# A change to a kernel

A Trainium2 kernel in Tile for eight cores. Each change is traced through the code before it is run; then its result is given, and at the end why.

## The inputs

From the reference program:

~~~python
D_MODEL = 1024
BATCH = 1
SEQ = 256
DEPTH = 1
CHUNK = 64
N_META = 16
Q_BLOCK = 128
ROPE_THETA = 10000.0
NORM_EPS = 1e-6
NEG_INF = -1e30
FOX_HEADS = 8
FOX_HEAD_DIM = 64
DSA_HEADS = 8
Q_RANK = 256
KV_RANK = 128
QK_NOPE_DIM = 64
QK_ROPE_DIM = 32
V_HEAD_DIM = 64
IDX_HEADS = 4
IDX_HEAD_DIM = 64
IDX_ROPE_DIM = 32
IDX_TOPK_MAX = 256
N_EXPERTS = 32
TOP_K = 4
D_EXPERT = D_MODEL
SWIGLU_ALPHA = 1.702
SWIGLU_LIMIT = 7.0
EXPERT_BLOCK = 128
FOX_WIDTH = FOX_HEADS * FOX_HEAD_DIM
DSA_WIDTH = DSA_HEADS * V_HEAD_DIM
IN_SPLITS = (FOX_WIDTH, FOX_WIDTH, FOX_WIDTH, FOX_HEADS, Q_RANK, KV_RANK, QK_ROPE_DIM, IDX_HEAD_DIM, IDX_HEADS, D_MODEL, D_MODEL)
D_IN = sum(IN_SPLITS)
kernel_name = 'hybrid_fox_dsa_moe_meta_layer'
_drawn_inputs = setup_float32
def setup_float32(seed: int = 0) -> dict:
    key = jax.random.key(0)
    ks = jax.random.split(key, 24)
    f32 = jnp.float32
    L = DEPTH
    def nrm(k, shape, scale):
        return jax.random.normal(k, shape, f32) * scale
    def gain(k, shape):
        return 1.0 + 0.02 * jax.random.normal(k, shape, f32)
    return {
        'x': nrm(ks[0], (BATCH, SEQ, D_MODEL), 1.0),
        'meta_tokens': nrm(ks[1], (N_META, D_MODEL), 1.0),
        'norm_mix_g': gain(ks[2], (L, D_MODEL)),
        'w_in': nrm(ks[3], (L, D_MODEL, D_IN), D_MODEL ** -0.5),
        'b_forget': nrm(ks[4], (L, FOX_HEADS), 0.1),
        'q_norm_g': gain(ks[5], (L, Q_RANK)),
        'w_uq': nrm(ks[6], (L, Q_RANK, DSA_HEADS * (QK_NOPE_DIM + QK_ROPE_DIM)), Q_RANK ** -0.5),
        'kv_norm_g': gain(ks[7], (L, KV_RANK)),
        'w_uk': nrm(ks[8], (L, DSA_HEADS, QK_NOPE_DIM, KV_RANK), KV_RANK ** -0.5),
        'w_uv': nrm(ks[9], (L, DSA_HEADS, KV_RANK, V_HEAD_DIM), KV_RANK ** -0.5),
        'w_qidx': nrm(ks[10], (L, Q_RANK, IDX_HEADS * IDX_HEAD_DIM), Q_RANK ** -0.5),
        'kidx_ln_g': gain(ks[11], (L, IDX_HEAD_DIM)),
        'kidx_ln_b': nrm(ks[12], (L, IDX_HEAD_DIM), 0.02),
        'w_branch_a': nrm(ks[13], (L, FOX_WIDTH, D_MODEL), FOX_WIDTH ** -0.5),
        'w_branch_b': nrm(ks[14], (L, DSA_WIDTH, D_MODEL), DSA_WIDTH ** -0.5),
        'w_out': nrm(ks[15], (L, D_MODEL, D_MODEL), D_MODEL ** -0.5),
        'norm_ffn_g': gain(ks[16], (L, D_MODEL)),
        'w_router': nrm(ks[17], (L, D_MODEL, N_EXPERTS), D_MODEL ** -0.5),
        'b_router': nrm(ks[18], (L, N_EXPERTS), 0.01),
        'w_gate_up': nrm(ks[19], (L, N_EXPERTS, D_MODEL, 2 * D_EXPERT), D_MODEL ** -0.5),
        'b_gate_up': nrm(ks[20], (L, N_EXPERTS, 2 * D_EXPERT), 0.01),
        'w_down': nrm(ks[21], (L, N_EXPERTS, D_EXPERT, D_MODEL), D_EXPERT ** -0.5),
        'b_down': nrm(ks[22], (L, N_EXPERTS, D_MODEL), 0.01),
        'norm_final_g': gain(ks[23], (D_MODEL,)),
    }
def setup_float32(seed=0):
    import zlib
    import numpy as np
    out = dict(_drawn_inputs(seed))
    spreads = {}
    factors = {'kv_norm_g': 3.241, 'b_gate_up': 8.0, 'b_down': 8.0, 'norm_final_g': 2.904}
    for name, (base, spread) in spreads.items():
        noise = np.random.default_rng([zlib.crc32(name.encode()), seed]).standard_normal(out[name].shape)
        drawn = base * np.exp(spread * noise) if base else spread * noise
        out[name] = jnp.asarray(drawn.astype(out[name].dtype))
    for name, factor in factors.items():
        out[name] = (out[name] * factor).astype(out[name].dtype)
    return out
def setup_inputs():
    return {k: jnp.asarray(v).astype(jnp.bfloat16) for k, v in setup_float32(0).items()}
~~~

## The kernel

This version passes the check below. Parts that the changes do not touch are left out, as marked.

~~~python
import numpy as np
import ml_dtypes
import concourse.bass as bass
from concourse import mybir
F32 = mybir.dt.float32
F16 = mybir.dt.float16
BF16 = mybir.dt.bfloat16
ALU = mybir.AluOpType
ACT = mybir.ActivationFunctionType
AX = mybir.AxisListType
GROUPS = [list(range(8))]
EPS = 1e-6
NEG = -1e30
CAP = 64
def input_shard_spec():
    ax = ("core_a", "core_b", "hbm")
    return {
        "w_gate_up": (None, ax, None, None),
        "b_gate_up": (None, ax, None),
        "w_down": (None, ax, None, None),
        "w_branch_a": (None, None, ax),
        "w_branch_b": (None, None, ax),
        "w_out": (None, ax, None),
    }
def _tables():
# ... lines 26 to 40 left out
    adm_own = np.tile(np.where(adm[own], 0.0, NEG).astype(np.float32), (1, 4, 1))
    return rope_all, qtab, adm_own
def kernel(tc, ins, outs):
    nc = tc.nc
    V, S, G, PE, SY = nc.vector, nc.scalar, nc.gpsimd, nc.tensor, nc.sync
# ... lines 46 to 56 left out
    c_f32 = nc.inline_tensor(np.concatenate([i128, o128, rmat, np.tile(np.arange(64, dtype=np.float32), (128, 1)),
# ... lines 58 to 63 left out
    for e in range(4):
        for q in range(4):
            e16[4 * e + q, e // 2, q, e % 2] = 1.0
    c_e16 = nc.inline_tensor(e16.reshape(16, -1).astype(bf), name="c_e16")
    x, meta, w_in = ins["x"][0], ins["meta_tokens"], ins["w_in"][0]
    with tc.tile_pool(name="big", bufs=1) as big, tc.psum_pool(name="ps", bufs=8) as pp:
        size = {F32: 4, F16: 2, BF16: 2}
        class Mem:
            def __init__(self, total):
                self.small, self.gaps, self.live, self.pre = 0, [(4096, total)], {}, {}
            def tile(self, shape, dt, name, top=False):
                if name in self.pre:
                    return self.pre.pop(name)
                n = size[dt]
                for d in shape[1:]:
                    n *= d
                n = (n + 31) // 32 * 32
                if n <= 64 and not top:
                    self.small += n
                    assert self.small <= 4096
                    return big.tile(shape, dt, name=name, offset=self.small - n)
                fits = [g for g in self.gaps if g[1] - g[0] >= n]
                assert fits, (name, n, self.gaps, sorted((v, k) for k, v in self.live.items()))
                g = max(fits) if top else min(fits)
                self.gaps.remove(g)
                off = g[1] - n if top else g[0]
                rest = (g[0], off) if top else (off + n, g[1])
                if rest[1] > rest[0]:
                    self.gaps.append(rest)
                assert name not in self.live, name
                self.live[name] = (off, off + n)
                return big.tile(shape, dt, name=name, offset=off)
            def free(self, names):
                for nm in names.split():
                    if nm not in self.live:
                        continue
                    self.gaps.append(self.live.pop(nm))
                self.gaps.sort()
                out = []
                for g in self.gaps:
                    if out and out[-1][1] == g[0]:
                        out[-1] = (out[-1][0], g[1])
                    else:
                        out.append(g)
                self.gaps = out
        mem = Mem(212800)
        pre = {n: mem.tile(sh, dt, n) for n, sh, dt in (
# ... lines 111 to 114 left out
        pre.update({n: mem.tile(sh, dt, n, top=True) for n, sh, dt in (
            ("gu0", [128, 4, 8, 512], BF16), ("gu1", [128, 4, 8, 512], BF16), ("dn0", [128, 8, 1024], BF16),
            ("dn1", [128, 8, 1024], BF16), ("oall", [64, 8, 256], F16), ("oball", [128, 2, 512], F16), ("rcm", [128, 2, 1024], F16))})
        mem.pre = pre
        def ps(shape, dt=F32):
            return pp.tile(shape, dt, name="ps", tag="ps")
        def load(name, shape, dt, src, eng=None):
            t = mem.tile(shape, dt, name=name)
            (eng or SY).dma_start(out=t[:], in_=src)
            return t
        x01 = mem.tile([128, 2, 1024], BF16, name="x01")
        xom = mem.tile([64, 1024], BF16, name="xom")
        cb = load("cb", [128, 256], BF16, c_b16[:, :], S)
        idb, cneg = cb[:, 0:128], cb[:, 128:256]
        for j in range(2):
            SY.dma_start(out=xom[32 + 16 * j:48 + 16 * j, :], in_=x[bass.ds(pid * 16 + 128 * j, 16), :])
            S.dma_start(out=xom[16 * j:16 * j + 16, :], in_=meta[:, :])
        for j in range(2):
            SY.dma_start(out=x01[:, j, :], in_=x[128 * j:128 * j + 128, :])
        gain = mem.tile([18, 128], BF16, name="gain")
        for r, nm in ((0, "norm_mix_g"), (8, "norm_ffn_g"), (16, "q_norm_g")):
# ... lines 136 to 142 left out
        ch = load("ch", [128, 576], F16, c_f16[:, :])
        idh, trih, trii, onesh = ch[:, 0:128], ch[:, 128:256], ch[:, 256:384], ch[:, 384:512]
        selt = ch[:, 512:576].rearrange("p (j c) -> p j c", j=2)
        klg = load("klg", [128, 64], BF16, ins["kidx_ln_g"][0:1, :].to_broadcast([128, 64]), G)
# ... lines 147 to 153 left out
        w_f = mem.tile([128, 8, 193], BF16, name="w_f")
        for i in range(3):
            SY.dma_start(out=w_f[:, :, 64 * i:64 * i + 64], in_=wv[:, :, bass.ds(pid * 64 + 512 * i, 64)])
        SY.dma_start(out=w_f[:, :, 192:193], in_=wv[:, :, bass.ds(pid + 1536, 1)])
        w_uk = load("w_uk", [64, 8, 128], BF16, ins["w_uk"][0].rearrange("h n r -> n h r"))
        w_g = mem.tile([128, 8, 256], BF16, name="w_g")
        SY.dma_start(out=w_g[:, :, 0:128], in_=wv[:, :, bass.ds(pid * 128 + 2028, 128)])
        SY.dma_start(out=w_g[:, :, 128:256], in_=wv[:, :, bass.ds(pid * 128 + 3052, 128)])
        w_uv = load("w_uv", [128, 8, 64], BF16, ins["w_uv"][0].rearrange("h r v -> r h v"))
        wa = load("wa", [64, 8, 128], BF16, ins["w_branch_a"][0].rearrange("(h n) d -> n h d", h=8))
# ... lines 164 to 166 left out
        brt = load("brt", [32, 32], BF16, ins["b_router"][0:1, :].to_broadcast([32, 32]))
        gu_t, dn_t = [], {}
        wgu = ins["w_gate_up"][0]
        wdn = ins["w_down"][0]
        flow = []
        def chunk(out, in_):
            d = SY.dma_start(out=out, in_=in_).ins
            if len(flow) >= 4:
                tc.add_manual_dep(d, flow[-4].name, mybir.DependencyInfo(mybir.DependencyClass.Sync, mybir.DependencyReason.DATA),
                                  reason="bounded weight prefetch")
            flow.append(d)
        def load_gu(e):
            t = mem.tile([128, 4, 8, 512], BF16, name="gu%d" % e, top=True)
            v = wgu[e].rearrange("(k p) (h q f) -> p q k h f", p=128, h=2, q=4)
            for q in range(4):
                for k in (0, 4):
                    for h in range(2):
                        chunk(t[:, q, k:k + 4, 256 * h:256 * h + 256], v[:, q, k:k + 4, h, :])
            gu_t.append(t)
        def load_dn(e):
            t = mem.tile([128, 8, 1024], BF16, name="dn%d" % e, top=True)
            v = wdn[e].rearrange("(k p) f -> p k f", p=128)
            for k in range(8):
                chunk(t[:, k, :], v[:, k, :])
                dn_t[e, k] = t[:, k, :]
        def load_dn23(t):
            v = t[:].rearrange("p q k f -> p (q k f)").rearrange("p (k i d) -> p k i d", k=8, i=2)
            for k in range(8):
                for i in range(2):
                    chunk(v[:, k, i, :], wdn[2 + i].rearrange("(k p) f -> p k f", p=128)[:, k, :])
                    dn_t[2 + i, k] = v[:, k, i, :]
        load_gu(0)
        load_gu(1)
        gfin = mem.tile([128, 256], BF16, name="gfin")
        for g in range(4):
            SY.dma_start(out=gfin[32 * g:32 * g + 32, :], in_=ins["norm_final_g"][256 * g:256 * g + 256].unsqueeze(0).to_broadcast([32, 256]))
        bdn = load("bdn", [32, 1024], BF16, ins["b_down"][0])
        bgu = mem.tile([16, 2, 256], BF16, name="bgu")
        for e in range(4):
            SY.dma_start(out=bgu[4 * e:4 * e + 4], in_=ins["b_gate_up"][0][e].rearrange("(h q f) -> q h f", h=2, q=4))
        e16t = load("e16t", [16, 2, 4, 128], BF16, c_e16[:, :].rearrange("p (a b c) -> p a b c", a=2, b=4))
        load_dn(0)
        load_dn(1)
        pw = mem.tile([128, 8], F32, name="pw")
        V.memset(pw[:], -0.5)
        def rsqrt(out, in_, parts, n):
            G.tensor_tensor(out=out, in0=in_, in1=pw[:parts, :n], op=ALU.pow)
        with tc.manual_schedule(engines={mybir.EngineType.PE}):
            with tc.high_priority():
                pgn = ps([128, 18], BF16)
                PE.transpose(out=pgn[:], in_=gain[:], identity=idb[:18, :18])
                gmf = mem.tile([128, 8], F32, name="gmf")
                V.tensor_copy(out=gmf[:], in_=pgn[:, 0:8])
                gffn = mem.tile([128, 8], BF16, name="gffn")
                V.tensor_copy(out=gffn[:], in_=pgn[:, 8:16])
                qng = mem.tile([128, 2], BF16, name="qng")
                V.tensor_copy(out=qng[:], in_=pgn[:, 16:18])
                xoh = mem.tile([128, 8, 32], F16, name="xoh")
                xol = mem.tile([128, 8, 32], F16, name="xol")
                xoT = mem.tile([128, 8, 32], F32, name="xoT")
                xof = mem.tile([128, 8, 32], F32, name="xof")
                xT = mem.tile([128, 8, 272], BF16, name="xT")
# ... lines 229 to 233 left out
                V.tensor_tensor(out=xol[:], in0=xof[:], in1=xoh[:], op=ALU.subtract)
                S.copy(out=xT[:, :, 0:16], in_=pt[:, :, 0:16])
                for j in range(2):
                    p = ps([128, 8, 128], BF16)
                    for k in range(8):
                        PE.transpose(out=p[:, k, :], in_=x01[:, j, 128 * k:128 * k + 128], identity=idb)
                    if j:
                        V.tensor_copy(out=xT[:, :, 144:272], in_=p[:])
                    else:
                        S.copy(out=xT[:, :, 16:144], in_=p[:])
                last_x = S.copy(out=xoT[:], in_=pt[:, :, 32:64])
            sq = mem.tile([128, 1024], BF16, name="sq")
            ssx = mem.tile([128, 3], F32, name="ssx")
            V.memset(ssx[:], 1024.0)
            with tc.issue_after(last_x.ins):
                for j in range(2):
                    S.activation(out=sq[:], in_=x01[:, j, :], func=ACT.Square, accum_out=ssx[:, j:j + 1])
                S.activation(out=sq[:64], in_=xom[:], func=ACT.Square, accum_out=ssx[:64, 2:3])
            vx = mem.tile([128, 3], F32, name="vx")
            rx = mem.tile([128, 3], F32, name="rx")
            ex_ = mem.tile([128, 3], F32, name="ex_")
            eo = mem.tile([128, 1], F32, name="eo")
            V.memset(eo[:], 0.0)
            def x_scales():
                G.tensor_scalar(out=vx[:], in0=ssx[:], scalar1=1.0 / 1024, scalar2=EPS, op0=ALU.mult, op1=ALU.add)
                G.tensor_scalar(out=ex_[:], in0=vx[:], scalar1=EPS, scalar2=None, op0=ALU.mult)
                G.tensor_scalar(out=eo[32:64], in0=ex_[32:64, 2:3], scalar1=256.0, scalar2=None, op0=ALU.mult)
                rsqrt(rx[:], vx[:], 128, 3)
            x_scales()
            mem.free("x01 xom xof sq")
            with tc.high_priority():
                ki_f = mem.tile([128, 8, 64], F32, name="ki_f")
                ki_s = mem.tile([128, 8, 1], F32, name="ki_s")
                ki_h = mem.tile([128, 8, 64], F16, name="ki_h")
                ki_l = mem.tile([128, 8, 64], F16, name="ki_l")
                V.tensor_tensor(out=ki_f[:], in0=w_s[:, :, 416:480], in1=gmf[:].unsqueeze(2).to_broadcast([128, 8, 64]), op=ALU.mult)
                V.tensor_reduce(out=ki_s[:], in_=ki_f[:], axis=AX.X, op=ALU.add)
                V.scalar_tensor_tensor(out=ki_f[:], in0=ki_s[:].to_broadcast([128, 8, 64]), scalar=-1.0 / 64, in1=ki_f[:], op0=ALU.mult, op1=ALU.add)
                V.tensor_copy(out=ki_h[:], in_=ki_f[:])
                last_fold = V.tensor_tensor(out=ki_l[:], in0=ki_f[:], in1=ki_h[:], op=ALU.subtract)
            A1 = mem.tile([128, 3, 64], F32, name="A1")
            A2 = mem.tile([128, 3, 32], F32, name="A2")
            A3 = mem.tile([128, 3, 64], F32, name="A3")
            A4 = mem.tile([128, 3, 32], F32, name="A4")
            def rows3(ap, n):
                return ap.unsqueeze(1).to_broadcast([128, 3, n])
            for dst, tmp, v in ((A1, A2, klg), (A3, A4, klb)):
# ... lines 281 to 285 left out
            w_qr = mem.tile([128, 2, 256], BF16, name="w_qr")
# ... lines 287 to 290 left out
            w_qs = mem.tile([128, 2, 256], BF16, name="w_qs")
# ... lines 292 to 296 left out
            with tc.high_priority():
# ... lines 298 to 306 left out
                cqf = mem.tile([128, 2, 32], F32, name="cqf")
                cqh = mem.tile([128, 2, 32], F16, name="cqh")
                cql = mem.tile([128, 2, 32], F16, name="cql")
# ... lines 310 to 312 left out
                sqc = mem.tile([128, 2, 32], F32, name="sqc")
# ... lines 314 to 320 left out
                qiT = mem.tile([64, 4, 32], F32, name="qiT")
                qiS = mem.tile([64, 4, 32], F32, name="qiS")
# ... lines 323 to 332 left out
            with tc.issue_after(last_fold.ins):
                wfh = mem.tile([128, 8, 193], F16, name="wfh")
                for k in range(8):
                    V.tensor_scalar(out=wfh[:, k, :], in0=w_f[:, k, :], scalar1=gmf[:, k:k + 1], scalar2=None, op0=ALU.mult)
                w_ck = mem.tile([128, 8, 160], F16, name="w_ck")
# ... lines 338 to 343 left out
            vfox = mem.tile([128, 3, 64], F16, name="vfox")
            V.tensor_tensor(out=vfox[:], in0=pvf[:, :, 0:64], in1=rx[:].unsqueeze(2).to_broadcast([128, 3, 64]), op=ALU.mult)
            zf = mem.tile([128, 3], F32, name="zf")
# ... lines 347 to 352 left out
            with tc.high_priority():
                sqk = mem.tile([128, 128], F32, name="sqk")
                st = mem.tile([128, 2, 3], F32, name="st")
                for j in range(3):
                    S.activation(out=sqk[:, 0:64], in_=pki[:, j, :], func=ACT.Square, accum_out=st[:, 0, j:j + 1])
                kro = mem.tile([128, 3, 64], F32, name="kro")
                ktm = mem.tile([128, 3, 32], F32, name="ktm")
# ... lines 360 to 363 left out
                rr = mem.tile([128, 2, 3], F32, name="rr")
# ... lines 365 to 371 left out
                kiT = mem.tile([64, 272], F32, name="kiT")
                S.copy(out=kiT[:, 0:144], in_=pkT[:, 0:144])
                V.tensor_copy(out=kiT[:, 144:272], in_=pkT[:, 144:272])
                iwq = mem.tile([32, 4], F32, name="iwq")
                S.copy(out=iwq[:], in_=piw[:])
                dw = mem.tile([32, 4, 32], F32, name="dw")
# ... lines 378 to 381 left out
                sqr = mem.tile([128, 4, 32], F32, name="sqr")
# ... lines 383 to 386 left out
                iw = mem.tile([128, 1], F32, name="iw")
                V.tensor_copy(out=iw[:], in_=pw_[:, 0:1])
                fq = mem.tile([128, 1], F32, name="fq")
                V.tensor_scalar(out=fq[:], in0=pw_[:, 1:2], scalar1=1.0 / 256, scalar2=None, op0=ALU.mult)
                rsqrt(fq[:], fq[:], 128, 1)
                nfq = mem.tile([128, 1], F32, name="nfq")
# ... lines 393 to 395 left out
                rl = mem.tile([128, 272], F32, name="rl")
# ... lines 397 to 399 left out
                wf = mem.tile([128, 272], F32, name="wf")
                V.tensor_tensor(out=wf[:], in0=pis[:], in1=admt[:], op=ALU.add)
            with tc.high_priority():
                m8 = mem.tile([128, 8], F32, name="m8")
# ... lines 404 to 406 left out
                sb = mem.tile([128, 272], F32, name="sb")
# ... lines 408 to 410 left out
            for j, n, c0 in tiles:
                dg = mem.tile([128, 128], F32, name="dg%d" % j)
                G.tensor_tensor(out=dg[:n, :n], in0=idf[:n, :n], in1=rx[:n, j:j + 1].to_broadcast([n, n]), op=ALU.mult)
                PE.matmul(out=prb[:, c0:c0 + n], lhsT=onesf[:n, :], rhs=dg[:n, :n], start=True, stop=True)
            rb = mem.tile([128, 272], F32, name="rb")
            S.copy(out=rb[:], in_=prb[:])
            za = mem.tile([128, 3], F32, name="za")
# ... lines 418 to 420 left out
            nlf = mem.tile([128, 3], F32, name="nlf")
            V.scalar_tensor_tensor(out=nlf[:], in0=zf[:], scalar=0.0, in1=za[:], op0=ALU.min, op1=ALU.subtract)
            nlh = mem.tile([128, 2, 3], F16, name="nlh")
# ... lines 424 to 427 left out
            qfT = mem.tile([64, 256], F16, name="qfT")
            kfT = mem.tile([64, 272], F16, name="kfT")
# ... lines 430 to 437 left out
            qrA = mem.tile([32, 8, 32], F32, name="qrA")
            qrB = mem.tile([32, 8, 32], F32, name="qrB")
            qrT = mem.tile([32, 8, 32], F16, name="qrT")
# ... lines 441 to 447 left out
            qn = mem.tile([64, 8, 32], F16, name="qn")
# ... lines 449 to 452 left out
            qlat = mem.tile([128, 8, 32], F16, name="qlat")
# ... lines 454 to 458 left out
            wgh = mem.tile([128, 8, 256], F16, name="wgh")
# ... lines 460 to 462 left out
            for b in range(2):
# ... lines 464 to 466 left out
                z = mem.tile([128, 256], F32, name="gz%d" % b)
                V.tensor_tensor(out=z[:], in0=p[:], in1=rb[:, 16:272], op=ALU.mult)
                g = mem.tile([128, 256], F16, name="sga" if b == 0 else "sgb")
# ... lines 470 to 472 left out
            for j in range(3):
                S.activation(out=sqk[:], in_=pck[:, j, 0:128], func=ACT.Square, accum_out=st[:, 1, j:j + 1])
            V.scalar_tensor_tensor(out=rr[:, 1, :], in0=st[:, 1, :], scalar=1.0 / 128, in1=ex_[:], op0=ALU.mult, op1=ALU.add)
            rsqrt(rr[:, 1, :], rr[:, 1, :], 128, 3)
            ckn = mem.tile([128, 3, 128], F16, name="ckn")
            for j in range(3):
                V.scalar_tensor_tensor(out=ckn[:, j, :], in0=pck[:, j, 0:128], scalar=rr[:, 1, j:j + 1], in1=kvg[:], op0=ALU.mult, op1=ALU.mult)
            kra = mem.tile([128, 3, 32], F32, name="kra")
            krb = mem.tile([128, 3, 32], F32, name="krb")
            krn = mem.tile([128, 3, 32], F16, name="krn")
            krs = mem.tile([128, 3, 32], F32, name="krs")
            S.copy(out=krs[:], in_=pck[:, :, 128:160])
            G.tensor_tensor(out=kra[:], in0=krs[:], in1=ropea[:, :, 0, :], op=ALU.mult)
            G.tensor_tensor(out=krb[:, :, 0:16], in0=krs[:, :, 16:32], in1=ropea[:, :, 1, 0:16], op=ALU.mult)
            G.tensor_tensor(out=krb[:, :, 16:32], in0=krs[:, :, 0:16], in1=ropea[:, :, 1, 16:32], op=ALU.mult)
            G.tensor_tensor(out=kra[:], in0=kra[:], in1=krb[:], op=ALU.add)
            G.tensor_tensor(out=krn[:], in0=kra[:], in1=rx[:].unsqueeze(2).to_broadcast([128, 3, 32]), op=ALU.mult)
            fT = mem.tile([128, 3, 256], F16, name="fT")
            zfx = mem.tile([128, 2], F32, name="zfx")
            nl3 = mem.tile([128, 2, 3, 128], F16, name="nl3")
            G.tensor_copy(out=nl3[:], in_=nlh[:].unsqueeze(3).to_broadcast([128, 2, 3, 128]))
            for a in range(2):
                nk = 144 + 128 * a
                p = ps([128, nk])
                PE.matmul(out=p[:], lhsT=qfT[:, 128 * a:128 * a + 128], rhs=kfT[:, :nk], start=True, stop=False, skip_group_check=True)
                for i in range(2):
                    lb = [nl3[:, i, j, :] for j in range(3)]
                    PE.matmul(out=p[:, 0:16], lhsT=lb[2][:16], rhs=trii[:16, 0:16], start=False, stop=False, skip_group_check=True)
                    PE.matmul(out=p[:, 16:144], lhsT=lb[2][:16], rhs=onesh[:16, :], start=False, stop=False, skip_group_check=True)
                    PE.matmul(out=p[:, 16:144], lhsT=lb[0], rhs=trii, start=False, stop=False, skip_group_check=True)
                    if a:
                        PE.matmul(out=p[:, 144:272], lhsT=lb[2][:16], rhs=onesh[:16, :], start=False, stop=False, skip_group_check=True)
                        PE.matmul(out=p[:, 144:272], lhsT=lb[0], rhs=onesh, start=False, stop=False, skip_group_check=True)
                        PE.matmul(out=p[:, 144:272], lhsT=lb[1], rhs=trii, start=False, stop=False, skip_group_check=True)
                PE.matmul(out=p[:, 16 + 128 * a:nk], lhsT=idb, rhs=cneg, start=False, stop=True, skip_group_check=True)
                mnf = mem.tile([128, 1], F32, name="mnf%d" % a)
                V.tensor_reduce(out=mnf[:], in_=p[:], axis=AX.X, op=ALU.max)
                V.tensor_scalar(out=mnf[:], in0=mnf[:], scalar1=-1.0, scalar2=None, op0=ALU.mult)
                prf = mem.tile([128, nk], F16, name="prf%d" % a)
# ... lines 512 to 525 left out
            oa = mem.tile([64, 256], F16, name="oa")
            S.copy(out=oa[:], in_=poa[:])
            oall = mem.tile([64, 8, 256], F16, name="oall")
            with tc.collective(replica_groups=GROUPS, shared_outs=[oall[:]], sems=1) as cc:
                cc.remote_dma_broadcast_einops(oall[:], oa[:], remote_sem=cc.sems[0], repeat="R p f -> S p R f")
                cc.wait_inc(cc.sems[0], 16, acquire=[oall[:]])
            ckT = mem.tile([128, 272], F16, name="ckT")
            krT = mem.tile([32, 272], F16, name="krT")
            pc = ps([128, 272], F16)
            pk = ps([32, 272], F16)
            for j, n, c0 in tiles:
                PE.transpose(out=pc[:, c0:c0 + n], in_=ckn[:n, j, :], identity=idh[:n, :n])
                PE.transpose(out=pk[:, c0:c0 + n], in_=krn[:n, j, :], identity=idh[:n, :n])
            S.copy(out=ckT[:], in_=pc[:])
            S.copy(out=krT[:], in_=pk[:])
            with tc.high_priority():
                pT = mem.tile([128, 3, 256], F16, name="pT")
                sc = 96 ** -0.5
                for a in range(2):
                    p = ps([128, 272])
                    PE.matmul(out=p[:], lhsT=qlat[:, 4 * a:4 * a + 4, :].rearrange("p h c -> p (h c)"), rhs=ckT[:], start=True, stop=False)
                    PE.matmul(out=p[:], lhsT=qrT[:, 4 * a:4 * a + 4, :].rearrange("p h c -> p (h c)"), rhs=krT[:], start=False, stop=True)
                    sneg = mem.tile([128, 272], F32, name="sneg%d" % a)
                    mn = mem.tile([128, 1], F32, name="mn%d" % a)
                    V.tensor_tensor_reduce(out=sneg[:], in0=p[:], in1=sb[:], scale=-sc, scalar=3e38, op0=ALU.add, op1=ALU.min, accum_out=mn[:])
                    V.tensor_tensor(out=mn[:], in0=mn[:], in1=fq[:], op=ALU.mult)
                    pr = mem.tile([128, 272], F16, name="pr%d" % a)
                    z = mem.tile([128, 1], F32, name="z%d" % a)
# ... lines 554 to 559 left out
                    V.tensor_copy(out=pT[:, 0:2, 128 * a:128 * a + 128], in_=pt[:, 0:2, :])
                    S.copy(out=pT[:16, 2, 128 * a:128 * a + 128], in_=pt[:16, 2, :])
                olT = mem.tile([128, 8, 32], F16, name="olT")
                for a in range(2):
                    pol = ps([128, 128])
                    for i, (j, n, c0) in enumerate(tiles):
                        PE.matmul(out=pol[:], lhsT=ckn[:n, j, :], rhs=pT[:n, j, 128 * a:128 * a + 128], start=(i == 0), stop=(i == 2))
                    S.copy(out=olT[:, 4 * a:4 * a + 4, :].rearrange("p h c -> p (h c)"), in_=pol[:])
                pob = ps([32, 8, 64])
                for h in range(8):
                    PE.matmul(out=pob[:, h, :], lhsT=olT[:, h, :], rhs=w_uv[:, h, :], start=True, stop=True)
                ob = mem.tile([32, 512], F16, name="ob")
                S.copy(out=ob[:], in_=pob[:].rearrange("p h c -> p (h c)"))
            pA = ps([128, 256])
            for h in range(8):
                PE.matmul(out=pA[:], lhsT=wa[:, h, :], rhs=oall[:, h, :], start=(h == 0), stop=(h == 7))
            mA = mem.tile([128, 256], F32, name="mA")
# ... lines 577 to 580 left out
        oball = mem.tile([128, 2, 512], F16, name="oball")
        with tc.collective(replica_groups=GROUPS, shared_outs=[oball[:]], sems=1) as cc:
            cc.remote_dma_broadcast_einops(oball[:], ob[:], remote_sem=cc.sems[0], repeat="R (j q) f -> S (R q) j f", sizes={"q": 16, "j": 2})
            cc.wait_inc(cc.sems[0], 16, acquire=[oball[:]])
# ... lines 585 to 587 left out
        obT = mem.tile([128, 4, 256], F16, name="obT")
        ptb = [ps([128, 2, 2, 128], F16) for _ in range(2)]
        ob4 = oball[:].rearrange("p j (f k) -> p j f k", k=4)
        for k in range(4):
            for j in range(2):
                PE.transpose(out=ptb[k // 2][:, k % 2, j, :], in_=ob4[:, j, :, k], identity=idh)
            if k == 1:
                S.copy(out=obT[:, 0:2, :], in_=ptb[0][:].rearrange("p k j t -> p k (j t)"))
        V.tensor_copy(out=obT[:, 2:4, :], in_=ptb[1][:].rearrange("p k j t -> p k (j t)"))
        pB = ps([128, 256])
        for k in range(4):
            PE.matmul(out=pB[:], lhsT=wb[:, k, :], rhs=obT[:, k, :], start=(k == 0), stop=(k == 3))
        mB = mem.tile([128, 256], F32, name="mB")
        V.tensor_tensor(out=mB[:], in0=pB[:], in1=sg[1][:], op=ALU.mult)
        mg = mem.tile([128, 256], F16, name="mg")
        V.tensor_tensor(out=mg[:], in0=mA[:], in1=mB[:], op=ALU.add)
        mo = mem.tile([128, 2, 1024], F16, name="mo")
        for j in range(2):
            for d in range(2):
                p = ps([128, 512])
                PE.matmul(out=p[:], lhsT=mg[:, 128 * j:128 * j + 128], rhs=wo[:, 512 * d:512 * d + 512], start=True, stop=True)
                if d:
                    S.copy(out=mo[:, j, 512 * d:512 * d + 512], in_=p[:])
                else:
                    V.tensor_copy(out=mo[:, j, 512 * d:512 * d + 512], in_=p[:])
        rcm = mem.tile([128, 2, 1024], F16, name="rcm")
        with tc.collective(replica_groups=GROUPS, shared_outs=[rcm[:]], sems=1) as cc:
            cc.remote_dma_broadcast_einops(rcm[:], mo[:], remote_sem=cc.sems[0], rearrange="R (S q) j f -> S (R q) j f", sizes={"q": 16})
            cc.wait_inc(cc.sems[0], 16, acquire=[rcm[:]])
# ... lines 617 to 621 left out
        h2 = mem.tile([128, 8, 32], F32, name="h2")
        V.tensor_tensor(out=h2[:], in0=pM[:], in1=xoT[:], op=ALU.add)
        mem.free("wo xoT rcm")
        sqh = mem.tile([128, 8, 32], F32, name="sqh")
        S.activation(out=sqh[:], in_=h2[:], func=ACT.Square)
        hn = mem.tile([128, 8, 32], F32, name="hn")
        V.tensor_tensor(out=hn[:], in0=h2[:], in1=gffn[:].unsqueeze(2).to_broadcast([128, 8, 32]), op=ALU.mult)
        hnh = mem.tile([128, 8, 32], F16, name="hnh")
        hnl = mem.tile([128, 8, 32], F16, name="hnl")
        V.tensor_copy(out=hnh[:], in_=hn[:])
        V.tensor_tensor(out=hnl[:], in0=hn[:], in1=hnh[:], op=ALU.subtract)
# ... lines 633 to 635 left out
        rh = mem.tile([32, 1], F32, name="rh")
        V.tensor_scalar(out=rh[:], in0=pS[:], scalar1=1.0 / 1024, scalar2=EPS, op0=ALU.mult, op1=ALU.add)
        rsqrt(rh[:], rh[:], 32, 1)
        pL = ps([32, 32])
        for k in range(8):
            PE.matmul(out=pL[:], lhsT=hnh[:, k, :], rhs=wr[:, k, :], start=(k == 0), stop=False)
        for k in range(8):
            PE.matmul(out=pL[:], lhsT=hnl[:, k, :], rhs=wr[:, k, :], start=False, stop=(k == 7))
        lg = mem.tile([32, 32], F32, name="lg")
        V.scalar_tensor_tensor(out=lg[:], in0=pL[:], scalar=rh[:], in1=brt[:], op0=ALU.mult, op1=ALU.add)
        t8 = mem.tile([32, 8], F32, name="t8")
        V.max(out=t8[:], in_=lg[:])
        t4 = mem.tile([32, 8], F32, name="t4")
        V.memset(t4[:], 3e38)
        V.tensor_copy(out=t4[:, 0:4], in_=t8[:, 0:4])
        lr = mem.tile([32, 32], F32, name="lr")
        V.match_replace(out=lr[:], in_to_replace=t4[:], in_values=lg[:], imm_value=-3e38)
        nm = mem.tile([32, 1], F32, name="nm")
        V.tensor_scalar(out=nm[:], in0=t8[:, 0:1], scalar1=-1.0, scalar2=None, op0=ALU.mult)
        ex = mem.tile([32, 32], F32, name="ex")
        S.activation(out=ex[:], in_=lg[:], func=ACT.Exp, bias=nm[:], scale=1.0)
        gx = mem.tile([32, 32], F32, name="gx")
        zg = mem.tile([32, 1], F32, name="zg")
        V.scalar_tensor_tensor(out=gx[:], in0=lr[:], scalar=-2e38, in1=ex[:], op0=ALU.is_lt, op1=ALU.mult, accum_out=zg[:])
        V.reciprocal(out=zg[:], in_=zg[:])
        hx = mem.tile([32, 1056], F16, name="hx")
        V.tensor_scalar(out=hx[:, 1024:1056], in0=gx[:], scalar1=zg[:], scalar2=None, op0=ALU.mult)
# ... lines 663 to 665 left out
        S.activation(out=hx[:, 0:512], in_=pt[:, 0:512], func=ACT.Copy, scale=rh[:])
        V.tensor_scalar(out=hx[:, 512:1024], in0=pt[:, 512:1024], scalar1=rh[:], scalar2=None, op0=ALU.mult)
        mem.free("hn sqh")
        hall = mem.tile([128, 2, 1056], F16, name="hall")
        with tc.collective(replica_groups=GROUPS, shared_outs=[hall[:]], sems=1) as cc:
            cc.remote_dma_broadcast_einops(hall[:], hx[:], remote_sem=cc.sems[0], repeat="R (j q) f -> S (R q) j f", sizes={"q": 16, "j": 2})
            cc.wait_inc(cc.sems[0], 16, acquire=[hall[:]])
        pG = ps([32, 32], F16)
        PE.transpose(out=pG[:], in_=hx[:, 1024:1056], identity=idh[:32, :32])
        gTt = mem.tile([32, 32], F16, name="gTt")
        V.tensor_copy(out=gTt[:], in_=pG[:])
        pF = ps([128, 256])
        def residual():
            for g in range(4):
                o = pF[32 * g:32 * g + 32, :]
                PE.matmul(out=o, lhsT=gTt[:], rhs=bdn[:, 256 * g:256 * g + 256], start=True, stop=False, skip_group_check=True)
                for i in range(2):
                    PE.matmul(out=o[:, 128 * i:128 * i + 128], lhsT=h2[:, 2 * g + i, :], rhs=idf, start=False, stop=False, skip_group_check=True)
        g4 = mem.tile([128, 2, 4], F32, name="g4")
        V.tensor_copy(out=g4[:], in_=hall[:, :, bass.ds(pid * 4 + 1024, 4)])
        se = mem.tile([128, 2, 4], F16, name="se")
        V.tensor_scalar(out=se[:], in0=g4[:], scalar1=0.0, scalar2=None, op0=ALU.is_gt)
        g4h = mem.tile([128, 2, 4], F32, name="g4h")
        G.tensor_scalar(out=g4h[:], in0=g4[:], scalar1=0.5, scalar2=None, op0=ALU.mult)
        pk4 = ps([128, 2, 4])
        PE.matmul(out=pk4[:, 0, :], lhsT=trih, rhs=se[:, 0, :], start=True, stop=True)
        PE.matmul(out=pk4[:, 1, :], lhsT=onesh, rhs=se[:, 0, :], start=True, stop=False)
        PE.matmul(out=pk4[:, 1, :], lhsT=trih, rhs=se[:, 1, :], start=False, stop=True)
        slot = mem.tile([128, 2, 4], F32, name="slot")
        V.tensor_scalar(out=slot[:], in0=se[:], scalar1=-4096.0, scalar2=4096.0, op0=ALU.mult, op1=ALU.add)
        V.tensor_tensor(out=slot[:], in0=pk4[:], in1=slot[:], op=ALU.add)
        disp = mem.tile([128, 2, 4, 64], F16, name="disp")
        dgt = mem.tile([128, 2, 4, 64], F16, name="dgt")
        xg = mem.tile([128, 2, 8, 128], F16, name="xg")
        dT = mem.tile([128, 2, 256], F16, name="dT")
        ysl = mem.tile([128, 2, 1024], F16, name="ysl")
        ysum = mem.tile([128, 2, 1024], F16, name="ysum")
        mt = {(n, i): mem.tile([128, 256], F16, n + str(i)) for n in ("gg", "tt", "ll", "aa") for i in range(2)}
        macT = mem.tile([128, 2, 8, 128], F16, name="macT")
        def spread():
            for b in range(2):
                for j in range(2):
                    e2 = slice(2 * b, 2 * b + 2)
                    V.tensor_tensor(out=disp[:, j, e2], in0=iot.unsqueeze(1).to_broadcast([128, 2, 64]),
                                    in1=slot[:, j, e2].unsqueeze(2).to_broadcast([128, 2, 64]), op=ALU.is_equal)
            for j in range(2):
                G.tensor_tensor(out=dgt[:, j], in0=disp[:, j], in1=g4h[:, j, :].unsqueeze(2).to_broadcast([128, 4, 64]), op=ALU.mult)
        def gather(b):
            for h in range(2):
                p = ps([128, 4, 128])
                for i in range(4):
                    k = 4 * h + i
                    for j in range(2):
                        PE.matmul(out=p[:, i, :], lhsT=hall[:, j, 128 * k:128 * k + 128],
                                  rhs=disp[:, j, 2 * b:2 * b + 2, :].rearrange("p e s -> p (e s)"), start=(j == 0), stop=(j == 1))
                if h:
                    S.copy(out=xg[:, b, 4:8, :], in_=p[:])
                else:
                    V.tensor_copy(out=xg[:, b, 0:4, :], in_=p[:])
        def gates_t():
            for b in range(2):
                p = ps([128, 256], F16)
                for j in range(2):
                    PE.transpose(out=p[:, 128 * j:128 * j + 128], in_=dgt[:, j, 2 * b:2 * b + 2, :].rearrange("p e s -> p (e s)"), identity=idh)
                S.copy(out=dT[:, b, :], in_=p[:])
        def bias(b, q):
            p = ps([128, 2, 256])
            PE.matmul(out=p[:].rearrange("p h f -> p (h f)"), lhsT=e16t[:, b, q, :], rhs=bgu[:].rearrange("p h f -> p (h f)"),
                      start=True, stop=False, skip_group_check=True)
            return p
        def gate_up(b, q, p=None):
            p = p or bias(b, q)
            for k in range(8):
                for i in range(2):
                    PE.matmul(out=p[64 * i:64 * i + 64], lhsT=xg[:, b, k, 64 * i:64 * i + 64], rhs=gu_t[2 * b + i][:, q, k, :].rearrange("p (h f) -> p h f", h=2),
                              start=False, stop=(k == 7), skip_group_check=True)
            gg, tt, ll, aa = (mt[n, q % 2] for n in ("gg", "tt", "ll", "aa"))
            V.tensor_scalar(out=gg[:], in0=p[:, 0], scalar1=7.0, scalar2=None, op0=ALU.min)
            S.activation(out=tt[:], in_=gg[:], func=ACT.Tanh, scale=0.851)
            V.tensor_scalar(out=ll[:], in0=p[:, 1], scalar1=7.0, scalar2=-7.0, op0=ALU.min, op1=ALU.max)
            V.scalar_tensor_tensor(out=gg[:], in0=ll[:], scalar=1.0, in1=gg[:], op0=ALU.add, op1=ALU.mult)
            V.scalar_tensor_tensor(out=aa[:], in0=tt[:], scalar=1.0, in1=gg[:], op0=ALU.add, op1=ALU.mult)
        def turn(b, q):
            p = ps([128, 2, 128], F16)
            for i in range(2):
                PE.transpose(out=p[:, i, :], in_=mt["aa", q % 2][:, 128 * i:128 * i + 128], identity=idh)
            S.copy(out=macT[:, b, 2 * q:2 * q + 2, :], in_=p[:])
        def down(py, b, ks):
            for k in ks:
                for d in range(2):
                    for i in range(2):
                        PE.matmul(out=py[d][64 * i:64 * i + 64, :], lhsT=macT[:, b, k, 64 * i:64 * i + 64],
                                  rhs=dn_t[2 * b + i, k][:, 512 * d:512 * d + 512], start=(k == 0), stop=(k == 7), skip_group_check=True)
        def pair(b, p0, hooks):
            for q in range(4):
                gate_up(b, q, p0 if q == 0 else None)
                if q:
                    turn(b, q - 1)
                if q in hooks:
                    hooks[q]()
            py = [ps([128, 512]) for _ in range(2)]
            down(py, b, range(6))
            turn(b, 3)
            down(py, b, range(6, 8))
            S.copy(out=ysl[:, b, 0:512], in_=py[0][:])
            V.tensor_copy(out=ysl[:, b, 512:1024], in_=py[1][:])
        spread()
        p0 = bias(0, 0)
        gather(0)
        pair(0, p0, {0: lambda: gather(1), 1: gates_t})
        load_dn23(gu_t[0])
        mem.free("gu1")
        pair(1, None, {})
        for d in range(2):
            for j in range(2):
                p = ps([128, 512])
                for b in range(2):
                    PE.matmul(out=p[:], lhsT=dT[:, b, 128 * j:128 * j + 128], rhs=ysl[:, b, 512 * d:512 * d + 512], start=(b == 0), stop=(b == 1))
                if d:
                    S.copy(out=ysum[:, j, 512 * d:512 * d + 512], in_=p[:])
                else:
                    V.tensor_copy(out=ysum[:, j, 512 * d:512 * d + 512], in_=p[:])
        residual()
        yrc = mem.tile([128, 2, 1024], F16, name="yrc")
        with tc.collective(replica_groups=GROUPS, shared_outs=[yrc[:]], sems=1) as cc:
            cc.remote_dma_broadcast_einops(yrc[:], ysum[:], remote_sem=cc.sems[0], rearrange="R (S q) j f -> S (R q) j f", sizes={"q": 16})
            cc.wait_inc(cc.sems[0], 16, acquire=[yrc[:]])
        for g in range(4):
            for j in range(2):
                PE.matmul(out=pF[32 * g:32 * g + 32, :], lhsT=selt[:, j, :], rhs=yrc[:, j, 256 * g:256 * g + 256], start=False, stop=(j == 1), skip_group_check=True)
        sf = mem.tile([128, 1], F32, name="sf")
        fjunk = mem.tile([128, 256], F32, name="fjunk")
        S.activation(out=fjunk[:], in_=pF[:], func=ACT.Square, accum_out=sf[:])
        pz = ps([128, 1])
        PE.matmul(out=pz[:], lhsT=rmf, rhs=sf[:], start=True, stop=True)
        rf = mem.tile([128, 1], F32, name="rf")
        V.tensor_scalar(out=rf[:], in0=pz[:], scalar1=1.0 / 1024, scalar2=EPS, op0=ALU.mult, op1=ALU.add)
        rsqrt(rf[:], rf[:], 128, 1)
        fo = mem.tile([128, 256], BF16, name="fo")
        V.scalar_tensor_tensor(out=fo[:], in0=pF[:], scalar=rf[:], in1=gfin[:], op0=ALU.mult, op1=ALU.mult)
        fall = mem.tile([128, 8, 256], BF16, name="fall")
        with tc.collective(replica_groups=GROUPS, shared_outs=[fall[:]], sems=1) as cc:
            cc.remote_dma_broadcast_einops(fall[:], fo[:], remote_sem=cc.sems[0], repeat="R p f -> S p R f")
            cc.wait_inc(cc.sems[0], 16, acquire=[fall[:]])
        ov = outs[0][0].rearrange("(j r q) (g f) -> g j q r f", j=2, r=8, g=4)
        for g in range(4):
            for j in range(2):
                p0 = 32 * g + 16 * j
                (SY, S)[j].dma_start(out=ov[g, j], in_=fall[p0:p0 + 16, :, :])
~~~

## The check

Each version is built for the chip and then run in the instruction-level simulator with its race detector on. The run must end, and the outputs must be finite and agree with the reference within bounds. A version can fail by a data race, a semaphore race, a deadlock, NaN or inf, wrong values, a read of memory that it has not written, or a refusal by the build. The simulator fills memory that was never written with NaN and refuses most reads of bytes that still belong to an earlier tile. Tile gives a tile its slot at its first write; tiles of one tag take their slots in the order in which the code first writes them, while other ready work may be reordered; a deadlock over slots is found when the kernel is built.

## Change 1, to the kernel above

~~~diff
--- before.py
+++ after.py
@@ -3,6 +3,7 @@
 import concourse.bass as bass
 from concourse import mybir
 F32 = mybir.dt.float32
+I32 = mybir.dt.int32
 F16 = mybir.dt.float16
 BF16 = mybir.dt.bfloat16
 ALU = mybir.AluOpType
@@ -67,7 +68,7 @@
     c_e16 = nc.inline_tensor(e16.reshape(16, -1).astype(bf), name="c_e16")
     x, meta, w_in = ins["x"][0], ins["meta_tokens"], ins["w_in"][0]
     with tc.tile_pool(name="big", bufs=1) as big, tc.psum_pool(name="ps", bufs=8) as pp:
-        size = {F32: 4, F16: 2, BF16: 2}
+        size = {F32: 4, I32: 4, F16: 2, BF16: 2}
         class Mem:
             def __init__(self, total):
                 self.small, self.gaps, self.live, self.pre = 0, [(4096, total)], {}, {}
@@ -674,8 +675,7 @@
         PE.transpose(out=pG[:], in_=hx[:, 1024:1056], identity=idh[:32, :32])
         gTt = mem.tile([32, 32], F16, name="gTt")
         V.tensor_copy(out=gTt[:], in_=pG[:])
-        pF = ps([128, 256])
-        def residual():
+        def residual(pF):
             for g in range(4):
                 o = pF[32 * g:32 * g + 32, :]
                 PE.matmul(out=o, lhsT=gTt[:], rhs=bdn[:, 256 * g:256 * g + 256], start=True, stop=False, skip_group_check=True)
@@ -687,13 +687,15 @@
         V.tensor_scalar(out=se[:], in0=g4[:], scalar1=0.0, scalar2=None, op0=ALU.is_gt)
         g4h = mem.tile([128, 2, 4], F32, name="g4h")
         G.tensor_scalar(out=g4h[:], in0=g4[:], scalar1=0.5, scalar2=None, op0=ALU.mult)
-        pk4 = ps([128, 2, 4])
+        pk4 = ps([128, 3, 4])
         PE.matmul(out=pk4[:, 0, :], lhsT=trih, rhs=se[:, 0, :], start=True, stop=True)
         PE.matmul(out=pk4[:, 1, :], lhsT=onesh, rhs=se[:, 0, :], start=True, stop=False)
         PE.matmul(out=pk4[:, 1, :], lhsT=trih, rhs=se[:, 1, :], start=False, stop=True)
+        for j in range(2):
+            PE.matmul(out=pk4[:, 2, :], lhsT=onesh, rhs=se[:, j, :], start=(j == 0), stop=(j == 1))
         slot = mem.tile([128, 2, 4], F32, name="slot")
         V.tensor_scalar(out=slot[:], in0=se[:], scalar1=-4096.0, scalar2=4096.0, op0=ALU.mult, op1=ALU.add)
-        V.tensor_tensor(out=slot[:], in0=pk4[:], in1=slot[:], op=ALU.add)
+        V.tensor_tensor(out=slot[:], in0=pk4[:, 0:2], in1=slot[:], op=ALU.add)
         disp = mem.tile([128, 2, 4, 64], F16, name="disp")
         dgt = mem.tile([128, 2, 4, 64], F16, name="dgt")
         xg = mem.tile([128, 2, 8, 128], F16, name="xg")
@@ -710,6 +712,12 @@
                                     in1=slot[:, j, e2].unsqueeze(2).to_broadcast([128, 2, 64]), op=ALU.is_equal)
             for j in range(2):
                 G.tensor_tensor(out=dgt[:, j], in0=disp[:, j], in1=g4h[:, j, :].unsqueeze(2).to_broadcast([128, 4, 64]), op=ALU.mult)
+        def most_tokens():
+            most = mem.tile([1, 1], F32, name="most")
+            mosti = mem.tile([1, 1], I32, name="mosti")
+            V.tensor_reduce(out=most[:], in_=pk4[0:1, 2, :], axis=AX.X, op=ALU.max)
+            V.tensor_copy(out=mosti[:], in_=most[:])
+            return nc.values_load(mosti[0:1, 0:1], min_val=0, max_val=256)
         def gather(b):
             for h in range(2):
                 p = ps([128, 4, 128])
@@ -733,11 +741,11 @@
             PE.matmul(out=p[:].rearrange("p h f -> p (h f)"), lhsT=e16t[:, b, q, :], rhs=bgu[:].rearrange("p h f -> p (h f)"),
                       start=True, stop=False, skip_group_check=True)
             return p
-        def gate_up(b, q, p=None):
+        def gate_up(b, q, w, p=None):
             p = p or bias(b, q)
             for k in range(8):
                 for i in range(2):
-                    PE.matmul(out=p[64 * i:64 * i + 64], lhsT=xg[:, b, k, 64 * i:64 * i + 64], rhs=gu_t[2 * b + i][:, q, k, :].rearrange("p (h f) -> p h f", h=2),
+                    PE.matmul(out=p[64 * i:64 * i + 64], lhsT=xg[:, b, k, 64 * i:64 * i + 64], rhs=w[i][:, q, k, :].rearrange("p (h f) -> p h f", h=2),
                               start=False, stop=(k == 7), skip_group_check=True)
             gg, tt, ll, aa = (mt[n, q % 2] for n in ("gg", "tt", "ll", "aa"))
             V.tensor_scalar(out=gg[:], in0=p[:, 0], scalar1=7.0, scalar2=None, op0=ALU.min)
@@ -756,9 +764,9 @@
                     for i in range(2):
                         PE.matmul(out=py[d][64 * i:64 * i + 64, :], lhsT=macT[:, b, k, 64 * i:64 * i + 64],
                                   rhs=dn_t[2 * b + i, k][:, 512 * d:512 * d + 512], start=(k == 0), stop=(k == 7), skip_group_check=True)
-        def pair(b, p0, hooks):
+        def pair(b, p0, hooks, w):
             for q in range(4):
-                gate_up(b, q, p0 if q == 0 else None)
+                gate_up(b, q, w, p0 if q == 0 else None)
                 if q:
                     turn(b, q - 1)
                 if q in hooks:
@@ -769,23 +777,47 @@
             down(py, b, range(6, 8))
             S.copy(out=ysl[:, b, 0:512], in_=py[0][:])
             V.tensor_copy(out=ysl[:, b, 512:1024], in_=py[1][:])
+        def combine(add):
+            for d in range(2):
+                for j in range(2):
+                    p = ps([128, 512])
+                    for b in range(2):
+                        PE.matmul(out=p[:], lhsT=dT[:, b, 128 * j:128 * j + 128], rhs=ysl[:, b, 512 * d:512 * d + 512], start=(b == 0), stop=(b == 1))
+                    o = ysum[:, j, 512 * d:512 * d + 512]
+                    if add:
+                        V.tensor_tensor(out=o, in0=o, in1=p[:], op=ALU.add)
+                    elif d:
+                        S.copy(out=o, in_=p[:])
+                    else:
+                        V.tensor_copy(out=o, in_=p[:])
         spread()
         p0 = bias(0, 0)
         gather(0)
-        pair(0, p0, {0: lambda: gather(1), 1: gates_t})
+        pair(0, p0, {0: lambda: gather(1), 1: gates_t}, gu_t[0:2])
+        most = most_tokens()
         load_dn23(gu_t[0])
         mem.free("gu1")
-        pair(1, None, {})
-        for d in range(2):
-            for j in range(2):
-                p = ps([128, 512])
+        pair(1, None, {}, gu_t[2:4])
+        combine(False)
+        def more(r):
+            with tc.If(most > CAP * r):
+                V.tensor_scalar(out=slot[:], in0=slot[:], scalar1=-float(CAP), scalar2=None, op0=ALU.add)
+                spread()
+                gates_t()
                 for b in range(2):
-                    PE.matmul(out=p[:], lhsT=dT[:, b, 128 * j:128 * j + 128], rhs=ysl[:, b, 512 * d:512 * d + 512], start=(b == 0), stop=(b == 1))
-                if d:
-                    S.copy(out=ysum[:, j, 512 * d:512 * d + 512], in_=p[:])
-                else:
-                    V.tensor_copy(out=ysum[:, j, 512 * d:512 * d + 512], in_=p[:])
-        residual()
+                    for i in range(2):
+                        v = wgu[2 * b + i].rearrange("(k p) (h q f) -> p q k h f", p=128, h=2, q=4)
+                        for q in range(4):
+                            for h in range(2):
+                                SY.dma_start(out=gu_t[2 + i][:, q, :, 256 * h:256 * h + 256], in_=v[:, q, :, h, :])
+                    gather(b)
+                    pair(b, None, {}, gu_t[2:4])
+                combine(True)
+                if r < 3:
+                    more(r + 1)
+        more(1)
+        pF = ps([128, 256])
+        residual(pF)
         yrc = mem.tile([128, 2, 1024], F16, name="yrc")
         with tc.collective(replica_groups=GROUPS, shared_outs=[yrc[:]], sems=1) as cc:
             cc.remote_dma_broadcast_einops(yrc[:], ysum[:], remote_sem=cc.sems[0], rearrange="R (S q) j f -> S (R q) j f", sizes={"q": 16})
~~~

### Trace

1. The diff, hunk by hunk.
 - `I32` is added, and `size` gains `I32: 4`.
 - `pF = ps([128, 256])` is removed before `residual`, which now takes `pF` as a parameter.
 - `pk4` grows to `[128, 3, 4]`. Two `onesh` matmuls fill row 2. The `slot` add reads `pk4[:, 0:2]`.
 - `most_tokens` is new: SBUF tiles `most` and `mosti`, a VectorE max, a cast, and `values_load`.
 - `gate_up` and `pair` take the weight list `w`.
 - `combine(add)` wraps the last PSUM-to-`ysum` loop.
 - `more(r)` is new: nested `tc.If` blocks that write `slot`, `disp`, `dgt`, `dT`, `gu_t[2]`, `gu_t[3]`, `xg`, `macT`, `ysl` and `ysum`, and take `ps` tiles.
 - `pF` is created after `more(1)`.

2. `pk4` is 3 × 4 × 4 = 48 bytes per partition, inside one bank. Does the third group damage the first two? Row 0 is one matmul with start and stop. Row 1 starts, then closes with `start=False, stop=True`. Only then does row 2 issue with `start=(j == 0)`. The Trainium skill's PSUM page says that `first_mm` clears the written bits of the bank and leaves the data, and that matmuls complete in program order. Rows 0 and 1 accumulate nothing more after that, so both sums survive. For row 2, j=0 overwrites and j=1 adds, which gives on every partition the count of chosen tokens per local expert. The values are integers up to 256, exact in fp32.

3. `V.tensor_tensor(out=slot[:], in0=pk4[:, 0:2], in1=slot[:], op=ALU.add)` now has `[128, 2, 4]` on every operand. Only one input is in PSUM, as VectorE requires.

4. `most_tokens` reads `pk4[0:1, 2, :]`, partition 0, four columns, all written in step 2. It reduces along the free axis into `[1, 1]` F32. `V.tensor_copy` casts to int32 in SBUF, exact at these sizes. `mem.tile` with I32 finds `size[I32] = 4`, rounds to 32 bytes and takes the small region, as does `most`. That adds 64 bytes to a region of 4096 that is never freed. Its total includes omitted lines; the printed small tiles are mostly 32 bytes each, well below a hundred of them, so a refusal is not indicated. `values_load` reads `mosti` after the cast wrote it, a dependency that Tile tracks. The bounds 0 and 256 cover every possible count, since each core sees 256 tokens.

5. Can holding `pk4` across pair 0 starve the eight `ps` slots? `pk4` is now live until the `most` reduction, whose code stands after `pair(0, ...)`. Between them come `bias(0,0)`, two tiles of each gather, three more biases, two tiles in `gates_t`, four in `turn` and two in `py`: sixteen first writes. At a peak such as the `py` pair plus a `turn` tile, plus `pk4`, four slots are held. Even if tile number eight wanted exactly the slot of `pk4`, the reader that frees it is a VectorE reduction depending on nothing but `pk4`. It does not wait on pair 0, so it is ready work that can go ahead. No cycle forms.

6. `pF` moved: was an early slot lost? A slot is given at the first write, and `residual` wrote `pF` after the combine loop before as well. It still does, through `residual(pF)`, after `more(1)`. `residual` reads `gTt`, `bdn`, `h2` and `idf`. No line between the two positions frees or overwrites them. The four quadrant groups and the later `yrc` matmuls keep their flags.

7. The weight lists. `pair(0, p0, {...}, gu_t[0:2])` gives `w[0] = gu_t[0]` and `w[1] = gu_t[1]`, the old `gu_t[2 * 0 + i]`. `pair(1, None, {}, gu_t[2:4])` gives the old `gu_t[2 + i]`. The calls `load_gu(2)` and `load_gu(3)` lie in omitted lines, but the old code indexed both at this same place, and every omitted range precedes pair 0, so the slice has two members. `gate_up(b, q, w, p0 if q == 0 else None)` matches the new argument order.

8. `combine(False)` repeats the old loop: j=0,1 under each d, ScalarE for d=1 and VectorE for d=0, into the same `ysum` slices. For `add=True`, `in0` is fp16 SBUF and `in1` is fp32 PSUM, again with one PSUM input, and the output is fp16 SBUF. Input and output are the same elements, in place and element for element.

9. The first trip of `more`, r=1: `most > 64`. Then `slot` drops by 64, so slots 64..127 become 0..63. Slots already served become negative and match no `iot` value. An unchosen token holds at least 4096, and after three trips at least 3904, also no match. r=2 tests 128 and r=3 tests 192, where slots 192..255 become 0..63. With the base trip that covers 256 tokens. The recursion stops by `if r < 3`.

10. Do the weights inside a trip belong to the right expert? For b=0, the DMAs bring experts 0 and 1 into `gu_t[2]` and `gu_t[3]`; `pair(0, None, {}, gu_t[2:4])` reads them. For b=1, experts 2 and 3 are brought in again before pair 1. The destination `[:, q, :, 256 * h:256 * h + 256]` is `[128, 8, 256]`, and `v[:, q, :, h, :]` is `[128, 8, 256]`. The write after the earlier matmul reads is a WAR on one tile, which Tile orders. `down` uses `dn_t[0, k]` and `dn_t[1, k]` from `dn0` and `dn1`, which no printed line frees and which pair 0, after the last omitted line, still reads. `dn_t[2 + i, k]` lies in the `gu0` tile, also unfreed.

11. Could `mem.free("gu1")` hand bytes to something that the trips still need? `gu1` is read by pair 0 only; trips read `gu_t[2:4]`. `yrc`, `sf`, `fjunk` and the rest are taken from gaps after the recursion, and neither `gu0`, `gu2` nor `gu3` is put back in the gaps by a printed line.

12. The order inside a trip: `spread` rewrites `disp` on VectorE and `dgt` on GpSimd, `gates_t` transposes `dgt` to `dT`, `gather(b)` fills `xg`, `pair` fills `ysl`, `combine(True)` reads `dT` and `ysl`. All are whole tiles with tracked accesses, and GpSimd touches SBUF only (`dgt`, `disp`, `g4h`).

13. What if the branch is not taken, or is taken by some cores only? `most` differs per core, but no collective stands inside the `tc.If`, so no peer waits for a skipped send. `ysum`, `gTt` and `h2`, read after the branch, were fully written before it, so a skip leaves no unwritten read of them. A taken trip only adds tokens beyond slot 63, which a capacity of 64 would have dropped; the result moves toward the reference. Semaphores across the branch are generated by Tile, and the kernel writes none of its own there.

14. Weighing. No fault has been found. The riskiest new access is the load of `mosti` into registers that steer three nested branches; it closes on `V.tensor_copy(out=mosti[:], in_=most[:])`, written just before it, and on bounds that contain every count. The next is the `pk4` slot held past pair 0, closed because its reader depends on `pk4` alone. What remains open is the builder's treatment of nested conditionals this large, about which nothing printed points to a refusal. The forecast is a pass.

Verdict before the run: it passes the check (chance of passing: 77 in 100).

### Result

The version passed the check.

## Why change 1 passed

A near version deadlocked:

~~~text
concourse.bass_interp.DeadlockException: Deadlock detected!
Tile ps_1547 (needed by I-1539, BassTileConditionalBlock from kernel.py::805) is waiting for a slot of tag 'ps' (without tag= or offset=, a tile's tag is its name) of pool 'ps' (bufs=8); only 1 of that tag's slots is held (by ps_1104), but this control-flow block can't start until as many are free as its body uses.
If the tiles on a line above must be live at the same time, raise bufs= for their tag or give some of them another tag.
Core 0, ins I-2718, InstRemoteDMABroadcastHostgenTriggerAnt from kernel.py::823 deadlocked waiting for instruction I-2714, InstTensorTensor from kernel.py::789 to complete in instruction I-2718
[cut]
~~~

From that version to this one:

~~~diff
--- before.py
+++ after.py
@@ -676,6 +676,5 @@
         gTt = mem.tile([32, 32], F16, name="gTt")
         V.tensor_copy(out=gTt[:], in_=pG[:])
-        pF = ps([128, 256])
-        def residual():
+        def residual(pF):
             for g in range(4):
                 o = pF[32 * g:32 * g + 32, :]
@@ -801,5 +800,4 @@
         pair(1, None, {}, gu_t[2:4])
         combine(False)
-        residual()
         def more(r):
             with tc.If(most > CAP * r):
@@ -819,4 +817,6 @@
                     more(r + 1)
         more(1)
+        pF = ps([128, 256])
+        residual(pF)
         yrc = mem.tile([128, 2, 1024], F16, name="yrc")
         with tc.collective(replica_groups=GROUPS, shared_outs=[yrc[:]], sems=1) as cc:
~~~

The riskiest place is the entry to `with tc.If(most > CAP * r):`. The near version's message states the rule: the conditional block "can't start until as many are free as its body uses". Slots of tag `ps` held from before the block therefore count against its body. The body can use all eight, since `gates_t`, `gather`, `pair` and `combine(True)` take many `ps` tiles in turn.

The near version called `residual()` before `more(1)`. Its matmuls are the first writes of `pF`, so `pF` took a slot there. It could give the slot up only after the `yrc` matmuls, the Square and the `fo` line, all behind the block. The message shows one slot held, by `ps_1104`. That is `pF`: the lines that differ move only its creation and its first write, and with them moved the deadlock is gone. The remote broadcast sends `ysum` and waits for a tensor-tensor; the only one that writes `ysum` is the add of `combine(True)`, inside the block that cannot start, so `yrc` never arrives and `pF` is never released.

Here `pF = ps([128, 256])` and `residual(pF)` follow `more(1)`, so `pF` is first written after the join. The other long-lived tile, `pk4`, has its last reader in `most_tokens()`, called before `pair(1, None, {}, gu_t[2:4])` and outside the block. The message's one held slot fits that.

Since the kernel before the change passed with `CAP = 64` and no extra trips, the arms were likely not taken. Their arithmetic is likely not run.

On a chip. No chip run of this version is shown, and a pass in the simulator leaves that open.

The trace in hindsight. The pass was reached without the deciding rule. Step 6 came nearest: it saw that `pF` takes its slot at first write, after `combine(False)`, but checked only that `residual`'s operands survive and that the matmul flags are kept. Step 5 asked about starvation for `pk4` across pair 0, and its sixteen first writes recount correctly; no step asked what is held when the `tc.If` begins.

Step 11 is false in "`yrc`, `sf`, `fjunk` and the rest are taken from gaps": `sf` and `rf` round to 32 bytes and go to the small region.

Steps 7 and 10 rested on left-out `load_gu` calls, and step 4's small-region total was a guess; the build settles that it fits. The builder's treatment of nested conditionals is settled too.

To carry over. To carry over: when a change adds a Tile conditional whose body takes tiles of a shared tag, list every tile of that tag first written before the block and last read after it, since, as the message puts it, the block "can't start until as many are free as its body uses".
